# A change to a kernel

A Trainium2 kernel in raw Bass. Each change is traced through the code before it is run; then its result is given, and at the end why.

## The inputs

From the reference program:

~~~python
D_MODEL = 1024
BATCH = 1
SEQ = 512
DEPTH = 1
HEAD_DIM = 64
NSA_HEADS = 8
NSA_GROUPS = 2
NSA_REP = NSA_HEADS // NSA_GROUPS
CMP_BLOCK = 32
CMP_STRIDE = 16
CMP_HIDDEN = 256
SEL_BLOCK = 64
SEL_TOPK = 16
NSA_WINDOW = 512
NSA_QBLOCK = 128
SWA_HEADS = 8
SWA_KV_HEADS = 2
SWA_REP = SWA_HEADS // SWA_KV_HEADS
SWA_WINDOW = 128
SWA_QBLOCK = 128
D_FF = 4 * D_MODEL
NUM_BUCKETS = 32
MAX_DISTANCE = 1024
N_BIAS_HEADS = NSA_HEADS + SWA_HEADS
RMS_EPS = 1e-6
NSA_Q_DIM = NSA_HEADS * HEAD_DIM
NSA_KV_DIM = NSA_GROUPS * HEAD_DIM
SWA_Q_DIM = SWA_HEADS * HEAD_DIM
SWA_KV_DIM = SWA_KV_HEADS * HEAD_DIM
IN_SIZES = (NSA_Q_DIM,) + (NSA_KV_DIM,) * 6 + (3 * NSA_HEADS, SWA_Q_DIM, SWA_KV_DIM, SWA_KV_DIM, D_MODEL, D_MODEL)
IN_DIM = int(sum(IN_SIZES))
IN_OFFSETS = tuple(int(o) for o in np.cumsum(IN_SIZES)[:-1])
DEPTH_2 = 2
GRID_W = 64
CTX_LEN = 256
A_HEADS = D_MODEL // (2 * HEAD_DIM)
A_WIDTH = A_HEADS * 2 * HEAD_DIM
A_IN_WIDTH = 4 * A_WIDTH
B_KV_HEADS = 4
def setup_inputs(seed=0):
    out = dict(first_inputs(seed))
    for name, value in second_inputs(seed + 1).items():
        if name != "x":
            out[name + "_2"] = value
    return out
def setup_inputs(seed=0):
    import zlib
    import numpy as np
    out = dict(_drawn_inputs(seed))
    spreads = {}
    factors = {'attn_sinks': 8.0,
     'b_mod_2': 7.546,
     'norm_g_2': 7.92,
     'a_lambda_q1_2': 8.0,
     'a_lambda_k1_2': 200.0,
     'a_lambda_q2_2': 3.334,
     'a_lambda_k2_2': 2.982,
     'a_subln_g_2': 8.0,
     'b_sink_2': 8.0,
     'final_g_2': 20.784}
    for name, (base, spread) in spreads.items():
        noise = np.random.default_rng([zlib.crc32(name.encode()), seed]).standard_normal(out[name].shape)
        drawn = base * np.exp(spread * noise) if base else spread * noise
        out[name] = jnp.asarray(drawn.astype(out[name].dtype))
    for name, factor in factors.items():
        out[name] = (out[name] * factor).astype(out[name].dtype)
    return out
~~~

## The kernel

This version passes the check below. Parts that the changes do not touch are left out, as marked.

~~~python
from contextlib import ExitStack
import concourse.bass as bass
from concourse import mybir
F32 = mybir.dt.float32
F32R = mybir.dt.float32r
ALU = mybir.AluOpType
ACT = mybir.ActivationFunctionType
AX = mybir.AxisListType
P = 128
D = 1024
KT = D // P
S = 512
C = 256
SC = S + C
QT = S // P
HD = 64
REP = 4
NCMP = 31
HID = 256
EPS = 1e-6
# ... lines 21 to 25 left out
MRAW = 4
# ... lines 27 to 32 left out
N_G = 16
N_UP = 8
N_OUT = 8
N_MLP = 64
N_MOD = 48
# ... lines 38 to 41 left out
U_UP = U_G + N_G
U_OUT = U_UP + N_UP
U_MLP = U_OUT + N_OUT
U_A = U_MLP + N_MLP
# ... lines 46 to 49 left out
U_END = U_BO + N_OUT
ATT_ORDER = [0, 1, 10, 11, 12, 2, 13, 3, 14, 4, 15, 5, 16, 6, 17, 7, 18, 8, 23, 9, 24, 19, 20, 21, 22]
U_TURN = 22
U_CPRE = [ATT_ORDER.index(5) + 1, ATT_ORDER.index(9) + 1]
# ... lines 54 to 60 stand in the diff
    KB = 1024
    with ExitStack() as ctx:
        def at(name, kb, shape, dt=F32):
            return nc.alloc_sbuf_tensor_at(name, shape, dt, offset=base + int(kb * KB))
        def sem(name):
            return ctx.enter_context(nc.semaphore(name))
# ... lines 67 to 69 left out
        x1h = at("x1h", 32, [P, KT, S], F32R)
        x1l = at("x1l", 48, [P, KT, S], F32R)
        x2h = at("x2h", 32, [P, KT, SC], F32R)
        x2l = at("x2l", 56, [P, KT, SC], F32R)
        hc = at("hc", 80, [P, KT, SC])
        c0 = 104
        ident = at("ident", c0, [P, P])
        ones = at("ones", c0 + 0.5, [P, P])
        small = at("small", c0 + 1, [P, 896])
        rstd = at("rstd", c0 + 4.5, [P, SC])
        sq = at("sq", c0 + 7.5, [P, 2, SC])
        sqsum = at("sqsum", c0 + 13.5, [P, SC])
# ... lines 82 to 146 left out
        tg_parts = [at("tg0", 64, [P, 4, 2, S]), at("tg1", z + 32, [P, 2, 2, S]), at("tg2", z + 72, [P, 2, 2, S])]
        tg = [tg_parts[0][:, m] if m < 4 else tg_parts[m // 2 - 1][:, m % 2] for m in range(8)]
        g_stage = at("g_stage", z + 80, [P, 3, S])
        f_t = at("f_t", z + 32, [P, KT, S])
# ... lines 151 to 154 left out
        mraw = at("mraw", z + 70, [P, MRAW, KT, P])
        crow = at("crow", z + 56, [P, 2, D])
# ... lines 157 to 163 stand in the diff
        o2 = at("o2", z, [P, KT, SC])
        a_q = [at("a_q0", z + 48, [P, SC]), at("a_q1", z + 24, [P, SC])]
# ... lines 166 to 171 left out
        cos_t = at("cos_t", z + 57, [P, S])
        sin_t = at("sin_t", z + 59, [P, S])
# ... lines 174 to 191 left out
        ps = ctx.enter_context(nc.psum_tensor("ps", [P, 8, 512], F32))
        cps = ps[:, 4:8].rearrange("p (v b) c -> p v (b c)", v=2)
        def pair(n):
            return ps[:, 2 * n:2 * n + 2].rearrange("p b c -> p (b c)")
        dbias = nc.dram_tensor("dbias", [16, 8, TBL], F32, kind="Internal").ap()
        half = KT // 2
        gates = nc.dram_tensor("gates", [8, P, 2, S], F32, kind="Internal").ap()
# ... lines 199 to 215 left out
        tab_in = sem("tab_in")
        ctx_in = sem("ctx_in")
# ... lines 218 to 224 stand in the diff
        def begin_after(eng, name):
            eng.wait_ge(phase_end, 3 * (PHASES.index(name) + 1))
        class Own:
            n = 0
        def done(ins):
            Own.n += 1
            ins.then_inc(v_self, 1)
        def settle(v):
            v.wait_ge(v_self, Own.n)
# ... lines 234 to 238 left out
        def split_high(act, u, i=None, step=0):
            if u >= U_END and i is None:
                return
            v = lambda c: c if i is None else i * step + c
            assert step % RAW == 0
            act.wait_ge(raw_in[u % RAW], 16 * (u // RAW + 1) if i is None else i * (16 * step // RAW) + 16 * (u // RAW + 1))
            if u < N_ATT + 1:
                if u >= SPL_ATT:
                    act.wait_ge(unit, u - SPL_ATT + 1)
            else:
                act.wait_ge(unit, v(u - SPL + 1))
            nc.scalar.activation(split(u)[0], raw[:, u % RAW], ACT.Copy).then_inc(w_hi, 1)
        def load_unit(sp, u, src, i=None, step=0):
# ... lines 252 to 256 left out
        def products(u, parts, k0=0, k1=KT, first=True, last=True):
            for k in range(k0, k1):
                for wi, w in enumerate(split(u)):
                    for o, xh, xl in parts:
                        mm = nc.tensor.matmul(o, w[:, k], xh(k), start=(first and k == k0 and wi == 0),
                                              stop=(last and k == k1 - 1 and wi == 1))
                    if wi == 0:
                        for o, xh, xl in parts:
                            mm = nc.tensor.matmul(o, w[:, k], xl(k), start=False, stop=False)
            return mm
# ... lines 267 to 270 left out
        def unit_done(eng, u, i=None, step=0):
            eng.wait_ge(unit, u + 1 if i is None else i * step + (u + 1))
        NORM_SEMS = ["src", "sq", "add", "mm", "ln", "r", "t", "hi", "lo"]
        class Norm:
            sems = {n: sem("norm_" + n) for n in NORM_SEMS}
            ends = dict.fromkeys(NORM_SEMS, 0)
            def __init__(self, **counts):
                self.base = dict(Norm.ends)
                for n in NORM_SEMS:
                    Norm.ends[n] += counts.get(n, 1 if n in ("mm", "ln", "r") else 8)
                self.src, self.sq, self.add, self.mm, self.ln, self.r, self.t, self.hi, self.lo = \
                    [Norm.sems[n] for n in NORM_SEMS]
            def wait(self, eng, name, count):
                eng.wait_ge(Norm.sems[name], self.base[name] + count)
        def square_tile(act, nm, k, src, n):
            if k >= 2:
                nm.wait(act, "add", k - 1)
            nc.scalar.activation(sq[:, k % 2, 0:n], src, ACT.Square).then_inc(nm.sq, 1)
# ... lines 289 to 295 left out
        def sum_features(pe, nm, n, bank, added=KT):
            nm.wait(pe, "add", added)
            mm = nc.tensor.matmul(ps[:, bank, 0:min(n, S)], ones[:], sqsum[:, 0:min(n, S)], start=True, stop=True)
            if n > S:
                mm = nc.tensor.matmul(ps[:, bank + 1, 0:n - S], ones[:], sqsum[:, S:n], start=True, stop=True)
            mm.then_inc(nm.mm, 1)
        def make_rstd(act, nm, n, bank):
            nm.wait(act, "mm", 1)
            src = ps[:, bank:bank + 2].rearrange("p b c -> p (b c)")[:, 0:n]
            nc.scalar.activation(rstd[:, 0:n], src, ACT.Ln, bias=eps_t[:], scale=1.0 / D).then_inc(nm.ln, 1)
            nm.wait(act, "ln", 1)
# ... lines 307 to 313 stand in the diff
        nm3b = Norm(add=0, mm=0)
        nm4 = Norm(src=0, add=4)
        nm4c = Norm(src=0, sq=0, add=0, mm=0, ln=0, r=0)
        sq_odd = sem("sq_odd")
        nm5 = Norm(src=0, hi=0, lo=0)
        n3_sum = sem("n3_sum")
        cvec = sem("cvec")
        epsh_ok = sem("epsh_ok")
# ... lines 322 to 327 left out
        gel_t = sem("gel_t")
        pr_mm = sem("pr_mm")
# ... lines 330 to 336 stand in the diff
        g_out = [sem(f"g_out{i}") for i in range(3)]
        gate_in = [sem(f"gate_in{i}") for i in range(2)]
        up_y = sem("up_y")
        up_hi = sem("up_hi")
        wo_free = [sem(f"wo_free{i}") for i in range(3)]
        wo_f = [sem(f"wo_f{i}") for i in range(3)]
# ... lines 343 to 346 left out
        ml_f = sem("ml_f")
        mod_in = [sem(f"mod_in{i}") for i in range(MRAW)]
        mod_mul = sem("mod_mul")
        crow_in = sem("crow_in")
        c_tanh = sem("c_tanh")
# ... lines 352 to 385 left out
        def attn_scores(pe, A, n, heads=range(REP)):
# ... lines 387 to 607 left out
        def steps2():
            out = []
            for kt in range(2):
                for i in range(QT):
# ... lines 612 to 616 left out
                    for rp in range(2):
                        out.append(dict(q=lambda j, qs=qs, kt=kt, rp=rp: b_q[halves(j % 2), kt * REP + 2 * rp + j // 2, qs],
# ... lines 619 to 625 left out
                                        first=True, end=True, last=(rp == 1),
# ... lines 627 to 630 left out
        A1 = Attn("at1", steps1(), 4, 512, sb1, pt1, 3, dict(act=fin1_act, dve=fin1_dve))
        A2 = Attn("at2", steps2(), 2, 1024, b_sb, b_pt, 3, dict(act=fin2_act, dve=fin2_dve))
        A2.k2 = sem("at2_hi")
        def gate_tiles(pe, x):
            for y in (2 * x, 2 * x + 1):
# ... lines 636 to 641 left out
                mm = products(u, [(ps[:, 5], lambda k: x1h[:, k, :], lambda k: x1l[:, k, :])], k, k + 1,
                              first=(k == 0), last=(k == KT - 1))
# ... lines 644 to 659 left out
        A1.tb = 1
        A1.between_pe, A1.between_act = gate_tiles, gate_out
# ... lines 662 to 664 left out
        def _(sp):
# ... lines 666 to 686 left out
            for u in range(RAW, N_ATT):
# ... lines 688 to 693 left out
                if RAW + 3 <= u < RAW + 19:
# ... lines 695 to 697 left out
                    sp.dma_start(strip_s[a:a + 8], bass.AP(dbias.tensor, 8 * 8 * TBL + 383 - a,
# ... lines 699 to 701 left out
            with sp.Fori(0, 3) as i:
                for j in range(4):
# ... lines 704 to 714 stand in the diff
                load_unit(sp, U_UP + j, t["w_up"][j])
            sp.dma_start(hc[:, :, 0:S], t["xT"]).then_inc(x_in[0], 16)
            sp.dma_start(hc[:, :, S:SC], t["ctxT"]).then_inc(ctx_in, 16)
            with sp.Fori(0, 2) as i:
                for j in range(4):
                    load_unit(sp, U_OUT + j, t["w_out"][bass.ds(i * 4 + j, 1)].rearrange("o p k m -> p (o k) m"), i, 4)
# ... lines 721 to 769 left out
        def _(pe):
# ... lines 771 to 789 left out
            for u in range(N_ATT):
                src = ATT_ORDER[u]
                split_ready(pe, u)
                if not IS_CMP[u]:
# ... lines 794 to 796 left out
                    if u == 0:
                        for k in range(KT):
                            nm1.wait(pe, "lo", k + 1)
                            mm = products(u, [(ps[:, 0], lambda k: x1h[:, k, :], lambda k: x1l[:, k, :])], k, k + 1,
                                          first=(k == 0), last=(k == KT - 1))
# ... lines 802 to 835 left out
            end_phase(pe, "prep")
            begin_after(pe, "prep")
# ... lines 838 to 844 stand in the diff
                if m >= 2:
                    pe.wait_ge(up_free, m - 1)
                split_ready(pe, U_UP + m)
                products(U_UP + m, [(ps[:, b], lambda k: o1h[:, k, :], lambda k: o1l[:, k, :])], 0, 4)
                products(U_UP + m, [(ps[:, b + 1], lambda k: o1h[:, k, :], lambda k: o1l[:, k, :])], 4, 8).then_inc(unit, 1)
            def staggered(pe, u0, tile_ready, parts):
                for k in range(KT + LAG):
                    for n in range(2):
                        c = k - n * LAG
                        if not 0 <= c < KT:
                            continue
                        if c == 0:
                            split_ready(pe, u0 + n)
                        if n == 0:
                            tile_ready(c)
                        mm = products(u0 + n, parts(n), c, c + 1, first=(c == 0), last=(c == KT - 1))
                        if c == KT - 1:
                            mm.then_inc(unit, 1)
            def out_products(n, u0, yh, yl, wide):
                with pe.Fori(0, 2) as i:
                    for j in range(4):
# ... lines 866 to 877 left out
                        else:
                            products(u0 + j, parts).then_inc(unit, 1)
            def y_parts(j):
                return [(ps[:, 6 + j % 2], lambda k: y1h[:, k, :], lambda k: y1l[:, k, :])]
            staggered(pe, U_OUT, lambda k: pe.wait_ge(up_free, k + 1), y_parts)
            for j in range(2, N_OUT):
# ... lines 884 to 904 stand in the diff
                            pe.wait_ge(ml_lo, i * 8 + 7)
                            products(u, [(ps[:, j % 4], lambda k: m_h[:, k, :], lambda k: m_l[:, k, :])], 0, 7, last=False)
                            pe.wait_ge(ml_lo, i * 8 + 8)
                            mm = products(u, [(ps[:, j % 4], lambda k: m_h[:, k, :], lambda k: m_l[:, k, :])], 7, 8, first=False)
# ... lines 909 to 920 stand in the diff
            nm3a.wait(pe, "add", KT - 1)
            nc.tensor.matmul(ps[:, 4], ones[:], sqsum[:, 0:S], start=True, stop=False)
            nm3a.wait(pe, "sq", KT)
            nc.tensor.matmul(ps[:, 4], ones[:], sq[:, 1, 0:S], start=False, stop=True).then_inc(nm3a.mm, 1)
            def first_ctx(j):
                split_ready(pe, U_A + j)
                return products(U_A + j, [(ps[:, 2 * j + 1, 0:C], lambda k: x2h[:, k, S:SC], lambda k: x2l[:, k, S:SC])])
            def first_x(j, k):
                return products(U_A + j, [(ps[:, 2 * j], lambda k: x2h[:, k, 0:S], lambda k: x2l[:, k, 0:S])], k, k + 1,
                                first=(k == 0), last=(k == KT - 1))
# ... lines 931 to 938 left out
            for k in range(KT + LAG):
                if k < KT:
                    nm3b.wait(pe, "lo", k + 1)
                    mm = first_x(0, k)
                    if k == KT - 1:
                        mm.then_inc(unit, 1)
# ... lines 945 to 951 stand in the diff
                    j, k = divmod(x, KT)
                    u = U_A + 4 * c + j
                    if k == 0:
                        split_ready(pe, u, i, 8)
                        if i is not None or c:
# ... lines 957 to 1009 left out
            def attend(head, more):
# ... lines 1011 to 1073 left out
                if not more:
                    dense(7)
                    assert pos[0] == N_OUT * (KT - 1)
            project((None, 0), 2 * KT, 2 * KT)
            all_heads(pe, attend)
            end_phase(pe, "heads")
# ... lines 1080 to 1086 stand in the diff
                    parts.append((ps[:, 2 * (u % 2) + 1, 0:C], lambda k: x2h[:, k, S:SC], lambda k: x2l[:, k, S:SC]))
                return parts
            staggered(pe, U_B, lambda k: nm4.wait(pe, "lo", k + 1), b_parts)
# ... lines 1090 to 1111 left out
        def _(act):
            for h in range(4):
                hs = slice(2 * h, 2 * h + 2)
# ... lines 1115 to 1128 left out
            for u in range(N_ATT):
# ... lines 1130 to 1136 left out
                if u in (0, 1):
                    act.wait_ge(raw_ev, u + 1)
                    for g in range(2):
                        for op in range(2):
                            src = vT[g * HD:(g + 1) * HD, u].rearrange("p (t o) -> p t o", o=2)[:, :, op]
# ... lines 1142 to 1148 left out
                if u == U_TURN - 1:
                    act.wait_ge(gel_t, 1)
                    nc.scalar.activation(gl2[:], gl1[:], ACT.Tanh, scale=GELU_C).then_inc(th_a, 1)
            split_high(act, N_ATT + 1)
            end_phase(act, "prep")
            begin_after(act, "prep")
            act.wait_ge(strips_in, 512)
# ... lines 1156 to 1163 stand in the diff
                act.wait_ge(up_y, m + 1)
# ... lines 1165 to 1179 stand in the diff
                act.dma_start(mraw[:, c], t["w_mod"][c].rearrange("p (k m) -> p k m", k=KT)).then_inc(mod_in[c], 16)
# ... lines 1181 to 1197 stand in the diff
                        nm3c.wait(act, "mm", 1)
                        nc.scalar.activation(rstd[:, S:SC], ps[:, 5, 0:C], ACT.Ln, bias=eps_t[:], scale=1.0 / D).then_inc(nm3c.ln, 1)
                        nm3c.wait(act, "ln", 1)
                        nc.scalar.activation(rstd[:, S:SC], rstd[:, S:SC], ACT.Exp, scale=-0.5).then_inc(nm3c.r, 1)
                    if last and k >= 0:
                        nm3c.wait(act, "t", k + 1)
                        shift_tile(k, 0, xn3, 1).then_inc(nm3c.hi, 1)
                    unit_done(act, U_MLP + j, i, 16)
                    if last and k == KT - 1:
                        act.wait_ge(ml_f, 4 + N_MLP)
                        square_tile(act, nm3a, k, f_t[:, k, :], S)
                    split_high(act, U_MLP + j + 2, i, 16)
                    if last and 0 <= k < KT - 1:
                        act.wait_ge(ml_f, 4 + N_MLP - KT + k + 1)
                        square_tile(act, nm3a, k, f_t[:, k, :], S)
                    if j < 8:
# ... lines 1214 to 1219 stand in the diff
                        act.dma_start(mraw[:, c % MRAW], t["w_mod"][bass.ds(i * 16 + c, 1)].rearrange("o p (k m) -> p (o k) m", k=KT)
                                      ).then_inc(mod_in[c % MRAW], 16)
                    elif j < 4:
                        for c in (2 * j, 2 * j + 1):
# ... lines 1224 to 1233 stand in the diff
            nc.scalar.activation(rstd[:, 0:S], varf[:], ACT.Ln).then_inc(nm3a.ln, 1)
            nm3a.wait(act, "ln", 1)
            nc.scalar.activation(rstd[:, 0:S], rstd[:, 0:S], ACT.Exp, scale=-0.5).then_inc(nm3a.r, 1)
            for k in range(KT):
                nm3b.wait(act, "src", k + 1)
# ... lines 1239 to 1245 left out
            def shifted(nm, l, ws):
                for k in range(KT):
                    nm.wait(act, "t", k + 1)
                    for w in ws:
                        ins = shift_tile(k, l, xn2, w)
                    ins.then_inc(nm.hi, 1)
# ... lines 1252 to 1265 stand in the diff
                    nc.scalar.activation(a_k[c % 2][:], src, ACT.Copy).then_inc(ha["k"], 1)
                elif j == 2:
# ... lines 1268 to 1274 stand in the diff
                    act.wait_ge(ha["o"], k + 1)
                nc.scalar.activation(x2h[:, k, :], o2[:, k, :], ACT.Copy).then_inc(ha["hi"], 1)
            def take_out(j):
                unit_done(act, U_AO + j)
# ... lines 1279 to 1347 left out
            for m in range(N_OUT):
# ... lines 1349 to 1354 left out
                elif m >= 2:
                    nm4.wait(act, "add", m // 2)
                nc.scalar.activation(sq[:, m % 2, :], hc[:, m, :], ACT.Square).then_inc(nm4.sq, 1)
            end_phase(act, "ao")
            begin_after(act, "ao")
            make_rstd(act, nm4, SC, 6)
            shifted(nm4, 1, (0,))
            end_phase(act, "norm4")
            begin_after(act, "norm4")
# ... lines 1364 to 1377 stand in the diff
                    nc.scalar.activation(b_vT[:, u - 10, :], pair(b)[:, 0:SC], ACT.Copy).then_inc(hb["free"], 1)
                else:
                    nc.scalar.activation(b_g[:, u - 12, :], ps[:, 2 * b], ACT.Tanh, scale=0.5).then_inc(hb["gt"], 1)
                    if u == 14:
                        pass
            end_phase(act, "bqkv")
# ... lines 1384 to 1395 left out
        def _(v):
# ... lines 1397 to 1445 left out
            for u in range(N_ATT):
# ... lines 1447 to 1455 left out
                if u in (0, 1):
# ... lines 1457 to 1459 left out
                    for g in range(2):
                        for op in range(2):
                            v.wait_ge(f_hi, 6 * u + 4)
                            src = vT[g * HD:(g + 1) * HD, u].rearrange("p (t o) -> p t o", o=2)[:, :, op]
# ... lines 1464 to 1523 left out
            done(nc.vector.tensor_scalar(lam, lame[:, 0:1], lame[:, 1:2], LAM_INIT, ALU.subtract, ALU.add))
            end_phase(v, "prep")
# ... lines 1526 to 1533 stand in the diff
                    v.wait_ge(gate_in[0], 16)
                if m == 2:
                    v.wait_ge(gate_in[1], 48)
                unit_done(v, U_UP + m)
                for h in range(2):
                    ins = nc.vector.scalar_tensor_tensor(out=tg[m][:, h, :], in0=tg[m][:, h, :], scalar=1.0,
# ... lines 1540 to 1544 left out
                nc.vector.scalar_tensor_tensor(out=y1l[:, m, :], in0=tg[m][:, 0, :], scalar=0.5, in1=y1h[:, m, :].bitcast(F32),
                                               op0=ALU.mult, op1=ALU.subtract).then_inc(up_free, 1)
# ... lines 1547 to 1557 stand in the diff
            v.wait_ge(x_in[0], 32)
            v.drain().then_inc(ml_f, 4)
            scaled = []
            for k in range(KT + 2):
                if k < KT:
                    done(nc.vector.scalar_tensor_tensor(out=f_t[:, k, :], in0=f_t[:, k, :],
# ... lines 1564 to 1566 left out
                if 1 <= k <= KT:
                    v.wait_ge(v_self, scaled[k - 1])
                    nc.vector.tensor_tensor(hc[:, k - 1, 0:S], hc[:, k - 1, 0:S], f_t[:, k - 1, :], ALU.add).then_inc(nm2b.src, 1)
                if k >= 2:
                    nm2b.wait(v, "hi", k - 1)
                    nc.vector.scalar_tensor_tensor(out=x1l[:, k - 2, :], in0=hc[:, k - 2, 0:S],
# ... lines 1573 to 1598 stand in the diff
                                                      in1=rstd[:, a:b], op0=ALU.mult, op1=ALU.mult)
            def low_tile(k, l, buf, w):
                a, b = ((0, S), (S, SC))[w]
# ... lines 1602 to 1610 stand in the diff
                        x_tile(k, 0, xn3, 1).then_inc(nm3c.t, 1)
                        nm3c.wait(v, "hi", k + 1)
                        low_tile(k, 0, xn3, 1).then_inc(nm3c.lo, 1)
                    unit_done(v, U_MLP + j, i, 16)
                    if j < 8:
                        v.wait_ge(ml_relu, i * 8 + (j + 1))
                        nc.vector.scalar_tensor_tensor(out=msq[:, j % 2, :], in0=ps[:, j % 4], scalar=0.0, in1=relu[:, j % 2, :],
                                                       op0=ALU.max, op1=ALU.mult).then_inc(ml_sq, 1)
                        v.wait_ge(ml_hi, i * 8 + (j + 1))
                        nc.vector.tensor_tensor(m_l[:, j, :], msq[:, j % 2, :], m_h[:, j, :].bitcast(F32),
# ... lines 1621 to 1628 stand in the diff
                        for c in (2 * j, 2 * j + 1):
                            nm3c.wait(v, "sq", c + 1)
                            if c:
                                nm3c.wait(v, "add", c)
                                nc.vector.tensor_tensor(sqsum[:, S:SC], sqsum[:, S:SC], sq[:, c % 2, S:SC], ALU.add).then_inc(nm3c.add, 1)
                            else:
                                nc.vector.tensor_copy(sqsum[:, S:SC], sq[:, 0, S:SC]).then_inc(nm3c.add, 1)
                    if not last:
                        c = j
                        v.wait_ge(mod_in[c % MRAW], i * (16 * 16 // MRAW) + 16 * (c // MRAW + 1))
                        nc.vector.memset(tick[:, 2:3], 0.0)
                        for w in range(2):
                            v.wait_ge(mod_mul, i * 32 + (2 * c + w + 2))
                            nc.vector.memset(tick[:, w:w + 1], 0.0)
                            nc.vector.tensor_tensor_reduce(
# ... lines 1644 to 1668 stand in the diff
                                           op1=ALU.add).then_inc(varf_ok, 1)
            nm3a.wait(v, "r", 1)
            scaled = []
            for k in range(KT + 1):
                if k < KT:
                    done(nc.vector.scalar_tensor_tensor(out=f_t[:, k, :], in0=f_t[:, k, :],
# ... lines 1675 to 1680 left out
            def modulated(nm, l, buf, ws):
# ... lines 1682 to 1687 left out
                for k in range(KT):
                    if k >= 2:
                        nm.wait(v, "lo", k - 1)
# ... lines 1691 to 1693 left out
                    if k:
# ... lines 1695 to 1702 stand in the diff
                wait_head(v, ready, head, 1, 1)
                wait_head(v, "ro", head, 2, n)
                nc.vector.tensor_tensor(ropea[:, 2, :], x[:, 0:S], cos_t[:], ALU.mult).then_inc(ha["c"], 1)
                nc.vector.stream_shuffle(ropea[:, 0, :], x[:, 0:S], SHUFFLE).then_inc(ha["c"], 1)
                wait_head(v, "c", head, 6, 3 * n + 2)
                nc.vector.tensor_tensor(ropea[:, 1, :], ropea[:, 0, :], sin_t[:], ALU.mult).then_inc(ha["c"], 1)
# ... lines 1709 to 1719 left out
                nc.vector.tensor_tensor(g[:], g[:], pair(3)[:, 0:SC], ALU.mult).then_inc(ha["on"], 1)
# ... lines 1721 to 1729 left out
                nc.vector.tensor_tensor(x2l[:, k, :], o2[:, k, :], x2h[:, k, :].bitcast(F32), ALU.subtract).then_inc(ha["lo"], 1)
# ... lines 1731 to 1735 left out
                nc.vector.tensor_tensor(x2l[:, k, :], o2[:, k, :], x2h[:, k, :].bitcast(F32), ALU.subtract).then_inc(ha["lo"], 1)
# ... lines 1737 to 1792 left out
            def residual(n, l, u0, wide, nm):
                v.drain().then_inc(wo_free[n], 2)
                for j in range(KT):
                    unit_done(v, u0 + j)
                    gcol = mod[:, l * 24 + 16 + j, :]
                    for w, a, b in ((0, 0, S), (1, S, SC))[0:1 + wide]:
                        src = (pair(j % 2) if wide else ps[:, j % 2])[:, a:b]
                        ins = nc.vector.scalar_tensor_tensor(out=hc[:, j, a:b], in0=src, scalar=gcol[:, w:w + 1],
# ... lines 1801 to 1806 left out
            for m in range(N_OUT):
# ... lines 1808 to 1813 left out
                for w, a, b in ((0, 0, S), (1, S, SC)):
                    ins = nc.vector.scalar_tensor_tensor(out=hc[:, m, a:b], in0=pair(m % 2)[:, a:b], scalar=gcol[:, w:w + 1],
                                                         in1=hc[:, m, a:b], op0=ALU.mult, op1=ALU.add)
                ins.then_inc(wo_free[1], 1)
                if m % 2:
                    nm4.wait(v, "sq", m)
                    if m == 1:
                        nc.vector.tensor_copy(sqsum[:], sq[:, 0, :]).then_inc(nm4.add, 1)
                    else:
                        nm4.wait(v, "add", m // 2)
                        nc.vector.tensor_tensor(sqsum[:], sqsum[:], sq[:, 0, :], ALU.add).then_inc(nm4.add, 1)
            end_phase(v, "ao")
            begin_after(v, "ao")
            modulated(nm4, 1, xn2, (0,))
            end_phase(v, "norm4")
            begin_after(v, "norm4")
            for u in range(N_B):
                if u < KT:
# ... lines 1832 to 1839 stand in the diff
                    nc.vector.stream_shuffle(ropeb[:, 0, :], x, SHUFFLE)
                    done(nc.vector.tensor_tensor(ropeb[:, 2, :], x, cos_t[:], ALU.mult))
                    settle(v)
                    done(nc.vector.tensor_tensor(ropeb[:, 1, :], ropeb[:, 0, :], sin_t[:], ALU.mult))
# ... lines 1844 to 1849 stand in the diff
                                                   op0=ALU.add, op1=ALU.mult).then_inc(hb["free"], 1)
                if u == 13:
                    for n in range(2):
                        v.wait_ge(hb["vt"], n + 1)
                        nc.vector.tensor_copy(b_v[:, :, n * P:(n + 1) * P],
                                              pair(2)[:, 0:SC].rearrange("p (b d) -> p b d", b=6)).then_inc(hb["ve"], 1)
# ... lines 1856 to 1870 left out
def _tables():
# ... lines 1872 to 1897 left out
    cos, sin = np.cos(ang).astype(f), np.sin(ang).astype(f)
    sin = np.where((feat % 32 < 16)[:, None], -sin, sin)
    return dict(ident=np.eye(P, dtype=f), onehot=onehot, selrows=selrows, cmask=cmask, bm0=bm0, bm1=bm1,
                cos=np.concatenate([cos, cos], 0), sin=np.concatenate([sin, sin], 0))
# ... lines 1902 to 1950 left out
        crow=np.stack([np.asarray(c_2)[0], np.asarray(c_ctx_2)], 0),
# ... lines 1952 to 1967 left out
~~~

## The check

Each version is built for the chip and then run in the instruction-level simulator with its race detector on. The run must end, and the outputs must be finite and agree with the reference within bounds. A version can fail by a data race, a semaphore race, a deadlock, NaN or inf, wrong values, a read of memory that it has not written, or a refusal by the build. The simulator fills memory that was never written with NaN and refuses most reads of bytes that still belong to an earlier tile. The race detector takes semaphore waits and drains, with what follows from them, as order. Queue order serves between TensorE's matmuls and transposes, except in the row-tile case below; on another engine it does not order a compute instruction's write after an earlier compute instruction's read, whatever the distance. It also counts as data races, when nothing orders them, two engines on one PSUM bank and 32-partition quadrant, reads included; two matmuls from different row tiles of one tiling mode into one bank and quadrant; and two Pool instructions in which different Q7 cores both read or both write the same 16 partitions, the cores being counted from each operand's start partition. A wait on an engine's compute instruction covers its earlier compute instructions. Most reads of SBUF or PSUM bytes last written under another tensor's name are refused, padding included.

## Change 1, to the kernel above

~~~diff
--- before.py
+++ after.py
@@ -54,7 +54,7 @@
 IS_CMP = [2 <= s < 10 for s in ATT_ORDER]
 PLAIN = [sum(not c for c in IS_CMP[:u]) for u in range(N_ATT + 1)]
 G_MIX_PRE, G_MIX_POST, G_MLP_PRE, G_MLP_POST, G_A, G_B, G_FINAL = range(7)
-LAG = 4
+LAG = 6
 SHUFFLE = [(i + 16) % 32 for i in range(32)]
 def build(nc, t, out):
     base = 16512
@@ -157,7 +157,7 @@
         ctanh = at("ctanh", z + 48, [P, 2, D])
         terms = at("terms", z + 64, [P, D])
         xn2 = at("xn2", z + 64, [P, 2, SC])
-        xn3 = at("xn3", z + 56, [P, 2, SC])
+        xn3 = at("xn3", z + 70, [P, 2, SC])
         sumh = at("sumh", z + 68, [P, S])
         epsh = at("epsh", z + 64, [P, S])
         varf = at("varf", z + 66, [P, S])
@@ -218,7 +218,7 @@
         out_done = sem("out_done")
         v_self = sem("v_self")
         block = ctx.enter_context(nc.Block())
-        PHASES = ["prep", "nsa", "wout", "norm2", "norm3", "heads", "ao", "norm4", "bqkv", "battn"]
+        PHASES = ["prep", "wout", "heads", "ao", "norm4", "bqkv", "battn"]
         phase_end = sem("phase_end")
         def end_phase(eng, name):
             eng.drain().then_inc(phase_end, 1)
@@ -307,7 +307,7 @@
             nc.scalar.activation(rstd[:, 0:n], rstd[:, 0:n], ACT.Exp, scale=-0.5).then_inc(nm.r, 1)
         none = dict(src=0, t=0, hi=0, lo=0)
         nm1 = Norm(src=0, t=0)
-        nm2a = Norm(**none, sq=0, add=10)
+        nm2a = Norm(**none, sq=0, add=KT + 1)
         nm2b = Norm(t=0, ln=0, r=0)
         nm3c = Norm(src=0)
         nm3a = Norm(**none, add=KT - 1)
@@ -330,7 +330,6 @@
         pr_ev = sem("pr_ev")
         up_free = sem("up_free")
         up_v = sem("up_v")
-        f_zero = sem("f_zero")
         g_tanh = sem("g_tanh")
         g_copy = sem("g_copy")
         g_norm = sem("g_norm")
@@ -704,11 +703,14 @@
                     load_unit(sp, U_G + 4 + j, t["w_g"][bass.ds(i * 4 + 4 + j, 1)].rearrange("o p k m -> p (o k) m"), i, 4)
             for j in range(RAW):
                 load_unit(sp, U_UP + j, t["w_up"][j])
-            begin_after(sp, "nsa")
+            sp.wait_ge(A1.m, REP * len(A1.steps))
+            for i in range(3):
+                sp.wait_ge(g_out[i], 16 * len(range(i, N_G // 2, 3)))
+            sp.dma_start(tg_parts[0][:, 0:2], gates[0:2].rearrange("m p h s -> p m h s")).then_inc(gate_in[0], 16)
+            sp.dma_start(tg_parts[0][:, 2:4], gates[2:4].rearrange("m p h s -> p m h s")).then_inc(gate_in[1], 16)
+            sp.wait_ge(A1.ol, A1.grp[-1])
             for i in range(3):
                 sp.wait_ge(g_out[i], 16 * len(range(i, N_G, 3)))
-            sp.dma_start(tg_parts[0][:, 0:2], gates[0:2].rearrange("m p h s -> p m h s")).then_inc(gate_in[0], 16)
-            sp.dma_start(tg_parts[0][:, 2:4], gates[2:4].rearrange("m p h s -> p m h s")).then_inc(gate_in[1], 16)
             for i in (1, 2):
                 sp.dma_start(tg_parts[i][:], gates[2 * i + 2:2 * i + 4].rearrange("m p h s -> p m h s")).then_inc(gate_in[1], 16)
             for j in range(RAW, N_UP):
@@ -838,7 +840,6 @@
             attn_pe(pe, A1)
             for x in range(A1.blk[-1], N_G * KT // 2):
                 gate_tiles(pe, x)
-            end_phase(pe, "nsa")
             pe.wait_ge(A1.ol, A1.grp[-1])
             for m in range(N_UP):
                 b = 2 * (m % 2)
@@ -884,21 +885,17 @@
                 split_ready(pe, U_OUT + j)
                 pe.wait_ge(wo_free[0], j + 1)
                 products(U_OUT + j, y_parts(j)).then_inc(unit, 1)
-            sum_features(pe, nm2a, S, 4, KT + 2)
+            nm2a.wait(pe, "add", KT + 1)
+            nc.tensor.matmul(ps[:, 3], ones[:], sqsum[:, 0:S], start=True, stop=False)
+            pe.wait_ge(wo_free[0], KT + 2)
+            nc.tensor.matmul(ps[:, 3], ones[:], sq[:, 1, 0:S], start=False, stop=True).then_inc(nm2a.mm, 1)
             end_phase(pe, "wout")
-            begin_after(pe, "wout")
-            end_phase(pe, "norm2")
             def mlp(i, js):
                 for j in js:
                     u = U_MLP + j
                     split_ready(pe, u, i, 16)
                     pe.wait_ge(ml_f, i * 16 + (j + 1))
-                    if j == 0:
-                        for k in range(KT):
-                            nm2b.wait(pe, "lo", k + 1)
-                            mm = products(u, [(ps[:, 0], lambda k: x1h[:, k, :], lambda k: x1l[:, k, :])], k, k + 1,
-                                          first=(k == 0), last=(k == KT - 1))
-                    elif j < 8:
+                    if j < 8:
                         mm = products(u, [(ps[:, j % 4], lambda k: x1h[:, k, :], lambda k: x1l[:, k, :])])
                     else:
                         if j == 8:
@@ -909,12 +906,16 @@
                         else:
                             mm = products(u, [(ps[:, j % 4], lambda k: m_h[:, k, :], lambda k: m_l[:, k, :])])
                     mm.then_inc(unit, 1)
-            with pe.Fori(0, 3) as i:
+            staggered(pe, U_MLP, lambda k: nm2b.wait(pe, "lo", k + 1),
+                      lambda n: [(ps[:, n], lambda k: x1h[:, k, :], lambda k: x1l[:, k, :])])
+            mlp(0, range(2, 16))
+            with pe.Fori(1, 3) as i:
                 mlp(i, range(16))
+            mlp(3, range(3))
             pe.wait_ge(mod_ev, 4)
             nm2b.wait(pe, "add", KT)
             nc.tensor.matmul(ps[:, 6], ones[:], sumh[:], start=True, stop=True).then_inc(nm2b.mm, 1)
-            mlp(3, range(5))
+            mlp(3, range(3, 5))
             nm3c.wait(pe, "add", KT)
             nc.tensor.matmul(ps[:, 5, 0:C], ones[:], sqsum[:, S:SC], start=True, stop=True).then_inc(nm3c.mm, 1)
             mlp(3, range(5, 16))
@@ -945,7 +946,6 @@
                 if k >= LAG:
                     mm = first_x(1, k - LAG)
             mm.then_inc(unit, 1)
-            end_phase(pe, "norm3")
             def project(head, pos, n):
                 i, c = head
                 for x in range(pos, pos + n):
@@ -1080,7 +1080,6 @@
             last_out()
             end_phase(pe, "ao")
             begin_after(pe, "ao")
-            end_phase(pe, "norm4")
             def b_parts(u):
                 parts = [(ps[:, 2 * (u % 2)], lambda k: x2h[:, k, 0:S], lambda k: x2l[:, k, 0:S])]
                 if 8 <= u < 12:
@@ -1156,8 +1155,6 @@
             attn_act(act, A1)
             for x in range(A1.blk[-1], 4 * N_G + 2):
                 gate_out(act, x)
-            end_phase(act, "nsa")
-            begin_after(act, "nsa")
             for m in range(N_UP):
                 unit_done(act, U_UP + m)
                 split_high(act, U_UP + m + 2)
@@ -1165,15 +1162,20 @@
                 nc.scalar.activation(y1h[:, m, :], tg[m][:, 0, :], ACT.Copy, scale=0.5).then_inc(up_hi, 1)
             act.dma_start(crow[:].rearrange("p v k -> p (v k)"), bass.AP(t["crow"].tensor, 0, [[0, P], [1, 2 * D]])
                           ).then_inc(crow_in, 16)
-            with act.Fori(0, 2) as i:
-                for j in range(4):
-                    unit_done(act, U_OUT + j, i, 4)
-                    split_high(act, U_OUT + j + 2, i, 4)
-                    nc.scalar.activation(f_t[:, bass.ds(i * 4 + j, 1), :].rearrange("p a s -> p (a s)"), ps[:, 6 + j % 2],
-                                         ACT.Copy).then_inc(wo_f[0], 1)
-                    nm2a.wait(act, "add", i * 4 + (j + 1))
-                    nc.scalar.activation(sq[:, j % 2, 0:S], ps[:, 6 + j % 2], ACT.Square).then_inc(wo_free[0], 1)
-            make_rstd(act, nm2a, S, 4)
+            def keep(j):
+                nc.scalar.activation(f_t[:, j, :], ps[:, 6 + j % 2], ACT.Copy).then_inc(wo_f[0], 1)
+            for j in range(N_OUT):
+                unit_done(act, U_OUT + j)
+                split_high(act, U_OUT + j + 2)
+                if j < N_OUT - 1:
+                    keep(j)
+                nm2a.wait(act, "add", j + 1)
+                nc.scalar.activation(sq[:, j % 2, 0:S], ps[:, 6 + j % 2], ACT.Square).then_inc(wo_free[0], 1)
+                if j == 2:
+                    act.wait_ge(crow_in, 16)
+                    nc.scalar.activation(ctanh[:], crow[:], ACT.Tanh, scale=0.5).then_inc(c_tanh, 1)
+            keep(N_OUT - 1)
+            make_rstd(act, nm2a, S, 3)
             end_phase(act, "wout")
             begin_after(act, "wout")
             for c in range(MRAW - 1):
@@ -1181,17 +1183,11 @@
             for k in range(KT):
                 nm2b.wait(act, "src", k + 1)
                 nc.scalar.activation(x1h[:, k, :], hc[:, k, 0:S], ACT.Copy, scale=gains[:, G_MLP_PRE, k:k + 1]).then_inc(nm2b.hi, 1)
-            for k in range(KT):
-                square_tile(act, nm2b, k, hc[:, k, 0:S], S)
-            act.wait_ge(crow_in, 16)
-            nc.scalar.activation(ctanh[:], crow[:], ACT.Tanh, scale=0.5).then_inc(c_tanh, 1)
-            end_phase(act, "norm2")
-            begin_after(act, "norm2")
             act.wait_ge(mod_ev, 1)
             def shift_tile(k, l, buf, w):
                 a, b = ((0, S), (S, SC))[w]
                 return nc.scalar.activation(x2h[:, k, a:b], buf[:, k % 2, a:b], ACT.Identity, bias=mod[:, l * 24 + k, w:w + 1])
-            def mlp(i, last):
+            def mlp(i, first, last):
                 for j in range(16):
                     k = j - 8
                     if last and j == 5:
@@ -1214,6 +1210,8 @@
                         nc.scalar.activation(relu[:, j % 2, :], ps[:, j % 4], ACT.Relu).then_inc(ml_relu, 1)
                         act.wait_ge(ml_sq, i * 8 + (j + 1))
                         nc.scalar.activation(m_h[:, j, :], msq[:, j % 2, :], ACT.Copy).then_inc(ml_hi, 1)
+                    if first and k >= 0:
+                        square_tile(act, nm2b, k, hc[:, k, 0:S], S)
                     if not last:
                         c = j + MRAW - 1
                         act.wait_ge(mod_mul, i * 32 + 2 * j + 2)
@@ -1224,10 +1222,13 @@
                             if c >= 2:
                                 nm3c.wait(act, "add", c - 1)
                             nc.scalar.activation(sq[:, c % 2, S:SC], hc[:, c, S:SC], ACT.Square).then_inc(nm3c.sq, 1)
-            with act.Fori(0, 3) as i:
-                mlp(i, False)
+            mlp(0, True, False)
+            with act.Fori(1, 3) as i:
+                mlp(i, False, False)
             act.wait_ge(ctx_in, 16)
-            mlp(3, True)
+            act.dma_start(cos_t[:], t["cos"]).then_inc(tab_in, 16)
+            act.dma_start(sin_t[:], t["sin"]).then_inc(tab_in, 16)
+            mlp(3, False, True)
             for c in range(MRAW - 1):
                 act.wait_ge(mod_in[c], 16 * (N_MOD // MRAW + 1))
             act.wait_ge(varf_ok, 1)
@@ -1252,14 +1253,13 @@
             for k in range(KT):
                 nm3b.wait(act, "t", k + 1)
                 shift_tile(k, 0, xn3, 0).then_inc(nm3b.hi, 1)
-            end_phase(act, "norm3")
-            begin_after(act, "norm3")
-            act.dma_start(cos_t[:], t["cos"]).then_inc(tab_in, 16)
-            act.dma_start(sin_t[:], t["sin"]).then_inc(tab_in, 16)
             def take(head, j, ahead):
                 i, c = head
                 unit_done(act, U_A + 4 * c + j, i, 8)
-                src = pair(j if i is None and c == 0 and j < 3 else 0)[:, 0:SC]
+                begins = i is None and c == 0
+                src = pair(j if begins and j < 3 else 0)[:, 0:SC]
+                if begins:
+                    split_high(act, U_A + j + 2)
                 if j == 0:
                     nc.scalar.activation(a_q[c % 2][:], src, ACT.Copy, scale=-0.125).then_inc(ha["q"], 1)
                 elif j == 1:
@@ -1268,7 +1268,7 @@
                     nc.scalar.activation(a_vT[:], src, ACT.Copy).then_inc(ha["v"], 1)
                 else:
                     nc.scalar.activation(a_g[c % 2][:], src, ACT.Tanh, scale=0.5).then_inc(ha["gt"], 1)
-                if ahead:
+                if ahead and not begins:
                     split_high(act, U_A + 4 * c + j + 2, i, 8)
             def high(k):
                 if k >= KT - 2:
@@ -1364,14 +1364,13 @@
             act.dma_start(bm0[:], t["bm0"]).then_inc(tab_in, 16)
             act.dma_start(bm1[:], t["bm1"]).then_inc(tab_in, 16)
             for u in range(N_B):
-                if u < KT:
-                    nm4c.wait(act, "t", u + 1)
-                    shift_tile(u, 1, xn2, 1).then_inc(nm4c.hi, 1)
                 unit_done(act, U_B + u)
                 split_high(act, U_B + u + 2)
                 b = u % 2
                 if u < 8:
                     nc.scalar.activation(b_q[:, u, :], ps[:, 2 * b], ACT.Copy, scale=-0.125).then_inc(hb["free"], 1)
+                    nm4c.wait(act, "t", u + 1)
+                    shift_tile(u, 1, xn2, 1).then_inc(nm4c.hi, 1)
                 elif u < 10:
                     nc.scalar.activation(b_k[:, u - 8, :], pair(b)[:, 0:SC], ACT.Copy).then_inc(hb["free"], 1)
                 elif u < 12:
@@ -1526,8 +1525,6 @@
             begin_after(v, "prep")
             v.wait_ge(strips_in, 512)
             attn_dve(v, A1)
-            end_phase(v, "nsa")
-            begin_after(v, "nsa")
             for m in range(N_UP):
                 b = m % 2
                 if m == 0:
@@ -1547,11 +1544,17 @@
             nc.vector.memset(sqsum[:, 0:S], 0.0).then_inc(nm2a.add, 2)
             nm2a.wait(v, "add", 2)
             v.drain().then_inc(wo_free[0], 2)
-            with v.Fori(0, 2) as i:
-                for j in range(4):
-                    v.wait_ge(wo_free[0], i * 4 + (j + 3))
-                    nm2a.wait(v, "add", i * 4 + (j + 2))
-                    nc.vector.tensor_tensor(sqsum[:, 0:S], sqsum[:, 0:S], sq[:, j % 2, 0:S], ALU.add).then_inc(nm2a.add, 1)
+            for j in range(N_OUT - 1):
+                v.wait_ge(wo_free[0], j + 3)
+                nm2a.wait(v, "add", j + 2)
+                nc.vector.tensor_tensor(sqsum[:, 0:S], sqsum[:, 0:S], sq[:, j % 2, 0:S], ALU.add).then_inc(nm2a.add, 1)
+            v.wait_ge(c_tanh, 1)
+            v.wait_ge(wo_f[0], N_OUT)
+            for w in range(2):
+                for h in range(2):
+                    hs = slice(h * 512, (h + 1) * 512)
+                    done(nc.vector.scalar_tensor_tensor(out=cps[:, w, hs], in0=ctanh[:, w, hs], scalar=1.0, in1=crow[:, w, hs],
+                                                        op0=ALU.add, op1=ALU.mult))
             nm2a.wait(v, "r", 1)
             end_phase(v, "wout")
             begin_after(v, "wout")
@@ -1573,26 +1576,9 @@
                                                    scalar=gains[:, G_MLP_PRE, k - 2:k - 1],
                                                    in1=x1h[:, k - 2, :].bitcast(F32), op0=ALU.mult,
                                                    op1=ALU.subtract).then_inc(nm2b.lo, 1)
-            for k in range(KT):
-                nm2b.wait(v, "sq", k + 1)
-                if k == 0:
-                    nc.vector.tensor_copy(sumh[:], sq[:, 0, 0:S]).then_inc(nm2b.add, 1)
-                else:
-                    nm2b.wait(v, "add", k)
-                    nc.vector.tensor_tensor(sumh[:], sumh[:], sq[:, k % 2, 0:S], ALU.add).then_inc(nm2b.add, 1)
-            nc.vector.memset(f_t[:], 0.0).then_inc(f_zero, 1)
-            end_phase(v, "norm2")
-            begin_after(v, "norm2")
-            v.wait_ge(c_tanh, 1)
-            for w in range(2):
-                for h in range(2):
-                    hs = slice(h * 512, (h + 1) * 512)
-                    done(nc.vector.scalar_tensor_tensor(out=cps[:, w, hs], in0=ctanh[:, w, hs], scalar=1.0, in1=crow[:, w, hs],
-                                                        op0=ALU.add, op1=ALU.mult))
             settle(v)
             v.drain().then_inc(mod_mul, 2)
             v.drain().then_inc(mod_ev, 1)
-            v.wait_ge(f_zero, 1)
             def x_tile(k, l, buf, w):
                 a, b = ((0, S), (S, SC))[w]
                 return nc.vector.scalar_tensor_tensor(out=buf[:, k % 2, a:b], in0=hc[:, k, a:b], scalar=mulx[:, l, w, k:k + 1],
@@ -1602,9 +1588,15 @@
                 return nc.vector.scalar_tensor_tensor(out=x2l[:, k, a:b], in0=buf[:, k % 2, a:b],
                                                       scalar=mod[:, l * 24 + k, w:w + 1], in1=x2h[:, k, a:b].bitcast(F32),
                                                       op0=ALU.add, op1=ALU.subtract)
-            def mlp(i, last):
+            def mlp(i, first, last):
                 for j in range(16):
                     k = j - 8
+                    if last and j == 4:
+                        nm2b.wait(v, "mm", 1)
+                        done(nc.vector.tensor_scalar(varf[:], ps[:, 6], 1.0 / D, EPS, ALU.mult, ALU.add))
+                        settle(v)
+                        nc.vector.scalar_tensor_tensor(out=epsh[:], in0=varf[:], scalar=EPS, in1=varf[:], op0=ALU.mult,
+                                                       op1=ALU.mult).then_inc(epsh_ok, 1)
                     if last and k >= 0:
                         if k == 0:
                             nm3c.wait(v, "r", 1)
@@ -1621,8 +1613,16 @@
                                                 ALU.subtract).then_inc(ml_lo, 1)
                         v.wait_ge(ml_lo, i * 8 + (j + 1))
                         nc.vector.memset(esk[:, 0:1], 0.0).then_inc(ml_f, 1)
+                    elif first:
+                        nc.vector.tensor_copy(f_t[:, k, :], ps[:, j % 4]).then_inc(ml_f, 1)
+                        nm2b.wait(v, "sq", k + 1)
+                        if k == 0:
+                            nc.vector.tensor_copy(sumh[:], sq[:, 0, 0:S]).then_inc(nm2b.add, 1)
+                        else:
+                            nm2b.wait(v, "add", k)
+                            nc.vector.tensor_tensor(sumh[:], sumh[:], sq[:, k % 2, 0:S], ALU.add).then_inc(nm2b.add, 1)
                     else:
-                        nc.vector.tensor_tensor(f_t[:, j - 8, :], ps[:, j % 4], f_t[:, j - 8, :], ALU.add).then_inc(ml_f, 1)
+                        nc.vector.tensor_tensor(f_t[:, k, :], ps[:, j % 4], f_t[:, k, :], ALU.add).then_inc(ml_f, 1)
                         if last and k < KT - 1:
                             add_square(v, nm3a, k, S)
                     if last and j < 4:
@@ -1644,25 +1644,24 @@
                                 out=terms[:], in0=mraw[:, c % MRAW].rearrange("p k m -> p (k m)"), in1=cps[:, w, :],
                                 scale=0.5, scalar=0.0, op0=ALU.mult, op1=ALU.add,
                                 accum_out=mcol[:, c, w:w + 1]).then_inc(mod_mul, 1)
-            with v.Fori(0, 3) as i:
-                mlp(i, False)
+            def mod_add(i):
                 v.wait_ge(mod_mul, i * 32 + 34)
                 nc.vector.tensor_tensor(mod[:, bass.ds(i * 16, 16), :], mcol,
                                         bmod[:, bass.ds(i * 16, 16)].unsqueeze(2).to_broadcast([P, 16, 2]),
                                         ALU.add).then_inc(mod_ev, 1)
+            mlp(0, True, False)
+            mod_add(0)
+            with v.Fori(1, 3) as i:
+                mlp(i, False, False)
+                mod_add(i)
             v.wait_ge(mod_ev, 4)
             for l in range(2):
                 for w in range(2):
                     done(nc.vector.scalar_tensor_tensor(out=mulx[:, l, w, :], in0=mod[:, l * 24 + 8:l * 24 + 16, w], scalar=1.0,
                                                         in1=gains[:, G_A + l, :], op0=ALU.add, op1=ALU.mult))
             settle(v)
-            nm2b.wait(v, "mm", 1)
-            done(nc.vector.tensor_scalar(varf[:], ps[:, 6], 1.0 / D, EPS, ALU.mult, ALU.add))
-            settle(v)
-            nc.vector.scalar_tensor_tensor(out=epsh[:], in0=varf[:], scalar=EPS, in1=varf[:], op0=ALU.mult,
-                                           op1=ALU.mult).then_inc(epsh_ok, 1)
             v.wait_ge(ctx_in, 16)
-            mlp(3, True)
+            mlp(3, False, True)
             v.wait_ge(epsh_ok, 1)
             nm3a.wait(v, "mm", 1)
             nc.vector.scalar_tensor_tensor(out=varf[:], in0=ps[:, 4], scalar=1.0 / D, in1=epsh[:], op0=ALU.mult,
@@ -1695,8 +1694,6 @@
                         low(k - 1)
                 low(KT - 1)
             modulated(nm3b, 0, xn3, (0,))
-            end_phase(v, "norm3")
-            begin_after(v, "norm3")
             v.wait_ge(tab_in, 32)
             def rotate(head, n, ready):
                 x = (a_q, a_k)[n][head[1] % 2]
@@ -1832,8 +1829,6 @@
                     if u >= 2:
                         nm4c.wait(v, "lo", u - 1)
                     x_tile(u, 1, xn2, 1).then_inc(nm4c.t, 1)
-                    nm4c.wait(v, "hi", u + 1)
-                    low_tile(u, 1, xn2, 1).then_inc(nm4c.lo, 1)
                 if u < 10:
                     x = b_q[:, u, :] if u < 8 else b_k[:, u - 8, 0:S]
                     v.wait_ge(hb["free"], u + 1)
@@ -1844,6 +1839,9 @@
                     settle(v)
                     done(nc.vector.tensor_tensor(x, ropeb[:, 1, :], ropeb[:, 2, :], ALU.add))
                     settle(v)
+                    if u < KT:
+                        nm4c.wait(v, "hi", u + 1)
+                        low_tile(u, 1, xn2, 1).then_inc(nm4c.lo, 1)
                 elif u >= 12:
                     v.wait_ge(hb["gt"], u - 11)
                     nc.vector.scalar_tensor_tensor(out=b_g[:, u - 12, :], in0=b_g[:, u - 12, :], scalar=1.0, in1=ps[:, 2 * (u % 2)],
~~~

### Trace

1. Hunks in order.
- `LAG` goes 4 to 6. `xn3` moves z+56 to z+70.
- `PHASES` loses nsa, norm2 and norm3. `nm2a` add becomes KT+1. `f_zero` goes.
- sp: gate loads wait on `A1.m`, `g_out` and `A1.ol`.
- pe: nsa end removed; `nm2a` sum goes to bank 3 in two matmuls; U_MLP is staggered; mlp(3) is split at 3 and 5; ends of norm2, norm3 and norm4 removed.
- act: static wout loop with `keep`, early `ctanh`; squares of `hc` move into mlp(0); cos/sin loads come before mlp(3); splits in `take` move; bqkv shift comes after the copy.
- v: 7 adds, `cps` in wout, `sumh` in mlp(0), `varf`/`epsh` at j==4 of mlp(3), `mod_add`; bqkv low part later.

2. Do the `nm2a` counts meet? The memset adds 2 and seven trips add 7, giving 9 = KT+1, which pe awaits. v at j=6 needs `wo_free[0]` 9 = 2 from the drain + 7 squares. act at j=7 needs add 8, given after v's j=5. pe's last wait is KT+2 = 10 = 2+8. The last square is in `sq[:, 1]`, the slot pe reads. The j=5 square there was added at count 8, before act overwrites it. This closes.

3. Does `cps` in banks 4 to 7 collide with products in banks 6 and 7? v waits `wo_f[0]` for N_OUT, given by `keep(7)`, which act issues after the last Square. A wait on an engine's compute instruction covers its earlier compute instructions, and act had itself waited for those units. Bank 3 now takes the sum; its up-projection reader finished before `up_free` 8, which the staggered U_OUT waits for. No pair is left unordered there.

4. Does the staggered MLP start hold with LAG 6? n=0 takes c=0..7 at k=0..7, and n=1 takes c=0..7 at k=6..13. Each n=0 tile waits `nm2b` lo; at k=7 n=0 has waited lo 8, and n=1 lags it. Outputs are banks 0 and 1, first trip. v's `f_t` copies in mlp(0) replace the zeroing, so every tile k is written before later accumulation.

5. Does the new place of the `nm2b` sum deadlock? pe issues j=0..2 of trip 3, waits `mod_ev` 4, and writes bank 6. v gives 1+3 = 4 counts before mlp(3), then waits `nm2b` mm at j==4, after unit j=3. pe issues unit 3 after the sum, and that sum needs nothing from v's j=3. `nm3c` add 8 comes from v's j=0..3, before pe's j=5. Closed. `epsh` and `varf` overlay `terms`, whose last writer is v itself, ended by the `mod_mul` wait in `mod_add`; `sumh` at z+68..70 is clear of both.

6. cos/sin at z+57..61 overlay `crow` z+56..64. `crow` is read by act's tanh and by v's `cps` products; act has waited `mod_ev` 1, raised by a drain after them. Closed.

7. What does `xn3` at z+70 share? Its size is 2·768·4 = 6144 bytes, z+70..z+76. `mraw` at z+70 has four slots of 8·128·4 = 4096 bytes: slot 0 is z+70..74, slot 1 is z+74..78. In mlp(3), k=0 writes `buf[:, 0, 512:768]`, bytes 2048..3072, inside slot 0. k=1 writes bytes 5120..6144, inside slot 1.

8. Are the `mraw` loads over by then? act loads `c = j + MRAW - 1` = j+3 into `mraw[:, c % MRAW]`. First looped trip, j=0: slot 3. Trip i=2, j=13: c=16, slot 0, chunk 48. j=14: chunk 49, slot 1. j=15: chunk 50, slot 2. Slot 0 thus receives 13 loads (chunks 0, 4, ..., 48), count 208. v's waits are `i * (16 * 16 // MRAW) + 16 * (c // MRAW + 1)` with c ≤ 15, so at most 128+64 = 192. The only wait for 208 is act's `mod_in[c], 16 * (N_MOD // MRAW + 1)`, printed after `mlp(3, False, True)`.

9. Does another edge order v's write at j=8 of mlp(3) after that DMA? v waits `ctx_in`, `nm3c` r, then units and `ml_*`. `nm3c` r comes from act instructions issued after the DMA, but issue does not mean landed: the Trainium skill's DMA page gives only the full completion semaphore as proof of landing. pe waits `mod_ev`, raised after `mod_mul` for chunks up to 47. sp is not seen waiting on `mod_in`. So the DMA write of chunk 48 and v's `x_tile(0, 0, xn3, 1)` meet unordered, and likewise chunk 49 with k=1. At z+56 the buffer was outside `mraw`.

10. Do the phase counts still agree? nsa, norm2 and norm3 vanish on all three engines. For norm4, `PHASES` keeps it at index 4, so `begin_after` waits for 15. act and v still end norm4, but pe's end is removed: 4·3+2 = 14. The fifteenth would need pe to end a later phase, while B products from U_B+2 need act's `split_high` past that wait. On the printed lines this stalls, but only after heads and ao.

11. bqkv order: act copies unit u, then waits `nm4c` t, which v gives before waiting `hb["free"]`; v takes lo after the rotation. No new cycle by itself.

12. Ranking: the overlay race is in mlp(3), missing an edge on every schedule, and is met before the norm4 stall. The forecast is a data race between the trailing `mraw` DMA and the `xn3` write, with the deadlock behind it.

Verdict before the run: it fails with a data race (chance of passing: 3 in 100).

### Result

The version failed with a data race.

~~~text
RaceCondition: Single-core race (core 0)
WRITE(xn3_112) without proper synchronization with prior op WRITE(mraw_107) that updates mod_in0 to 208, but this WRITE only waited on mod_in0 >= 192. The prior op is SDMA packets on HWDGE queue of Activation (qActDynamicHW) engines 0,1,2,3,4,5,6,7,8,9,10,11,12,13,14,15 (#69 on engine 0).
Prior Instruction I-9295 : ACT DMACopy out=[dt.float32@mraw_107_set:[[4096, 128], [1, 1024]], R64[Activation_bcreg0_lo:Activation_bcreg0_hi]] in=[dt.float32@in_w_mod_set:R[Activation_tmp_9293][[1024, 128], [1, 1024]], R64[Activation_bcreg0_lo:Activation_bcreg0_hi]] queue=qActDynamicHW mode=Copy oob_is_err=True cce_op=AluOpType.bypass single_packet=False ant_dge_precooked=True  update:S[mod_in0]+=16
Current Instruction I-12409 : DVE TensorScalarPtr wait:S[norm_r]>=3 out=[dt.float32@xn3_112_set+512:[[1536, 128], [1, 256]]] in=[dt.float32@hc_56_set+512:[[6144, 128], [1, 256]], dt.float32@small_59_set+346:[[896, 128], [1, 1]], dt.float32@rstd_60_set+512:[[768, 128], [1, 256]]] op0=AluOpType.mult reverse0=False op1=AluOpType.mult reverse1=False apply_transpose=False is_tensor_scalar_addr=False is_scalar_tensor_tensor=True is_tensor_tensor_scan=False negate_second_output=False  update:S[norm_t]++1
~~~

## Trying a fix

Steps 7 to 9 found this: `mod_in0` reaches 208 with I-9295, while I-12409, the `xn3` write, has only 192 behind it. Vector must await 208 on slots 0 and 1; z+56 would meet cos/sin. Step 10's missing fifteenth phase count is restored too.

~~~diff
--- before.py
+++ after.py
@@ -1081,4 +1081,5 @@
             end_phase(pe, "ao")
             begin_after(pe, "ao")
+            end_phase(pe, "norm4")
             def b_parts(u):
                 parts = [(ps[:, 2 * (u % 2)], lambda k: x2h[:, k, 0:S], lambda k: x2l[:, k, 0:S])]
@@ -1601,4 +1602,6 @@
                         if k == 0:
                             nm3c.wait(v, "r", 1)
+                            for c in range(2):
+                                v.wait_ge(mod_in[c], 16 * (N_MOD // MRAW + 1))
                         x_tile(k, 0, xn3, 1).then_inc(nm3c.t, 1)
                         nm3c.wait(v, "hi", k + 1)
~~~

Both 208 waits stand before the first `xn3` write; `xn3` ends inside slot 1, so slots 0 and 1 suffice. The DMAs were issued in trip 2 and need nothing from vector's last pass, so no cycle arises. The restored end gives `phase_end` 15 at norm4 and keeps later counts in step. The remaining risk is an overlay in left-out lines exposed by the removed norm3 barrier. Chance of passing: 80 in 100.

The patched version passed the check.

The pass confirms that the 208 waits order the `xn3` writes after the trailing loads; no chip was used. The fault is cured. DVE's first context tile now waits for two weight loads that nobody uses, and the change's removal of PE's norm4 end is taken back. ACT could instead wait for 208 before the Exp that raises `nm3c.r`. The norm4 hunk was not tested alone, so the stall is not proven.

## Why change 1 failed

The deciding rule is the skill's DMA page's: only the full completion count shows that a DMA's data has landed, and a later compute instruction of the issuing engine does not. Before the change `xn3` lay at z+56..62, clear of the ring at z+70..86, so loads past the last chunk used could land late without harm to it. A chip could let the weights overwrite `xn3`; this is not run, and many instructions lie between, so a late landing is unlikely.

The trace in hindsight. The forecast was right. Steps 7 to 9 decided it: overlay in bytes, 208 against 192, and issue not proving landing. Step 9 has one false order: "`nm3c` r, then units and `ml_*`". At j=8 the r wait stands last before `x_tile`, after units 0 to 7 and their `ml_*` waits; the finding does not change. The race of chunk 49 with k=1 is likely, not run by itself. Step 10's norm4 stall (15 awaited, 14 given) was never reached: the patched version restores PE's end, so its pass neither shows nor refutes the stall, which rests partly on left-out PE lines. The pass agrees with the closures in steps 2 to 6 and 11.

To carry over. When a scratch buffer moves onto a prefetch ring, compare the final semaphore count of each overlapped slot, including loads issued past the last one used, with the largest count awaited before the first write there, by the writing engine or by one whose later signal it waits for.
